# A change to a kernel

A Trainium2 kernel in Tile. Each change is traced through the code before it is run; then its result is given, and at the end why.

## The inputs

From the reference program:

~~~python
D_MODEL = 1024
BATCH = 1
SEQ = 512
DEPTH = 2
CHUNK = 64
N_META = 16
Q_BLOCK = 128
EPS = 1e-6
N_BRANCH = 4
CONV_W = D_MODEL // 4
CONV_K = 3
MLSTM_HEADS = 4
MLSTM_HEAD_DIM = D_MODEL // 16
MLSTM_W = MLSTM_HEADS * MLSTM_HEAD_DIM
S5_GROUP_CH = 16
S5_W = D_MODEL // 4
S5_GROUPS = S5_W // S5_GROUP_CH
S5_STATE = 64
S5_DT_MIN = 1e-3
S5_DT_MAX = 1e-1
S5_C_SCALE = 0.5
MLA_HEADS = 8
MLA_NOPE = 64
MLA_ROPE = 32
MLA_V = 64
MLA_Q_LORA = 3 * D_MODEL // 8
MLA_KV_LORA = D_MODEL // 4
ROPE_THETA = 10000.0
MLA_W = MLA_HEADS * MLA_V
BRANCH_WIDTHS = (CONV_W, MLSTM_W, S5_W, MLA_W)
MIX_W = CONV_W + MLSTM_W + S5_W + MLA_W
D_FF = 4 * D_MODEL
IN_SPLITS = (
    N_BRANCH * D_MODEL,
    CONV_W, CONV_W, CONV_W,
    MLSTM_W, MLSTM_W, MLSTM_W, MLSTM_W,
    MLSTM_HEADS, MLSTM_HEADS,
    S5_W,
    MLA_Q_LORA, MLA_KV_LORA, MLA_ROPE,
)
IN_W = sum(IN_SPLITS)
kernel_name = "chunk_causal_gated_hybrid_encoder"
~~~

The reference program's inputs, by name, type and shape:

~~~text
x: float32 [1, 512, 1024]
meta: float32 [16, 1024]
norm_gains: float32 [2, 4, 1024]
w_in: float32 [2, 1024, 6824]
conv_w: float32 [2, 3, 256]
mlstm_gate_b: float32 [2, 8]
mlstm_norm: float32 [2, 256]
s5_a_re: float32 [2, 16, 64]
s5_a_im: float32 [2, 16, 64]
s5_log_step: float32 [2, 16]
s5_b_re: float32 [2, 16, 64, 16]
s5_b_im: float32 [2, 16, 64, 16]
s5_c_re: float32 [2, 16, 16, 64]
s5_c_im: float32 [2, 16, 16, 64]
s5_d: float32 [2, 256]
s5_glu: float32 [2, 256, 512]
mla_q_norm: float32 [2, 384]
mla_kv_norm: float32 [2, 256]
mla_w_uq: float32 [2, 384, 768]
mla_w_ukv: float32 [2, 256, 1024]
w_branch: float32 [2, 1280, 1024]
w_out: float32 [2, 1024, 1024]
mlp_w1: float32 [2, 1024, 4096]
mlp_w2: float32 [2, 4096, 1024]
~~~

## The kernel

This version passes the check below. Parts that the changes do not touch are left out, as marked.

~~~python
import math
from contextlib import ExitStack
import numpy as np
import concourse.bass as bass
import concourse.tile as tile
from concourse import mybir
from concourse._compat import with_exitstack
F32 = mybir.dt.float32
F32R = mybir.dt.float32r
I32 = mybir.dt.int32
AF = mybir.ActivationFunctionType
ALU = mybir.AluOpType
AX = mybir.AxisListType
DEPTH = 2
D = 1024
META = 16
T = 528
TS = (0, 16, 144, 272, 400, 528)
CUT = 272
HALF = ((0, CUT), (CUT, T))
LAST = ((META, CUT), (CUT, T))
EPS = 1e-6
NEG = -1e30
NC = 132
TWO_PI_1 = 6.28125
TWO_PI_2 = 0.0019353071795864769
MAGIC = 12582912.0
SC = 96 ** -0.5
U_IN = 0
U_UKV = U_IN + 54
U_GLU = U_UKV + 2
U_BR = U_GLU + 1
U_OUT = U_BR + 10
U_W1 = U_OUT + 8
U_W2 = U_W1 + 32
NU = U_W2 + 32
U_UQ = NU
RAW = 3
NSLOT = 32
SLOT = 4 * CUT
P_NG, P_CW, P_GB, P_MN = 0, 32, 38, 39
P_ARE, P_AIM, P_LS = 41, 49, 57
P_QN, P_KN, P_DT = 65, 68, 70
NPAR = 78
C_ID, C_TRI, C_MASK, C_BONE = 0, 128, 256, 260
NCST = 262
class Model:
    GRAIN = 16
    def __init__(self):
        self.base, self.seen, self.rings = {}, {}, {}
    def opened(self, t, tag, bufs):
        ring = self.rings.setdefault(tag, [])
        at = 0.0
        if len(ring) >= bufs:
            at = float(self.seen[ring.pop(0)][1].max())
        ring.append(t.name)
        w = math.prod(t.shape[1:])
        self.seen[t.name] = (w, np.full((2, 4, -(-w // self.GRAIN)), at))
    def cells(self, ap):
        m = self.seen.get(ap.name)
        if m is None:
            return None
        dims = [tuple(d) for d in ap.ap]
        p0, f0 = divmod(ap.offset, m[0])
        span = sum((n - 1) * s for s, n in dims[1:])
        g = self.GRAIN
        return m[1][:, p0 // 32:(p0 + dims[0][1] - 1) // 32 + 1, f0 // g:(f0 + span) // g + 1]
    def issue(self, eng, cost, out, ins, lat, fresh=True):
        o, t = self.cells(out), eng.t
        cs = [c for c in map(self.cells, ins) if c is not None]
        for c in cs:
            t = max(t, float(c[0].max()))
        if o is not None and fresh:
# ... lines 74 to 81 left out
    def dma(self, out, in_):
        o, i = self.cells(out), self.cells(in_)
        t = self.queue
        if i is not None:
            t = max(t, float(i[0].max()))
        if o is not None:
            t = max(t, float(o[1].max()))
        self.queue = t + math.prod(out.shape) * 4 / 360e3
        if i is not None:
            np.maximum(i[1], self.queue + 2.0, out=i[1])
        if o is not None:
            o[:] = self.queue + 2.0
    last = queue = 0.0
class Pool:
    def __init__(self, pool, bufs, model):
        self.pool, self.bufs, self.model = pool, bufs, model
    def tile(self, shape, dtype, tag=None, name=None, bufs=None):
        bufs = bufs or self.bufs
        k = {} if tag is None else {"tag": tag, "bufs": bufs}
        t = self.pool.tile(shape, dtype, name=name, **k)
        self.model.opened(t, tag or name, bufs)
        return t
class Engine:
    def __init__(self, eng, model, cost, note):
        self.eng, self.model, self.cost, self.note, self.t = eng, model, cost, note, 0.0
    def __getattr__(self, name):
        f = getattr(self.eng, name)
        def call(*a, **k):
            out = k.get("out", a[0] if a else None)
            ins = [x for x in a[1:] + tuple(k.values()) if hasattr(x, "offset") and x is not out]
            n = math.prod((k["in_"] if name == "tensor_reduce" else out).shape[1:])
            self.model.issue(self, self.cost(name, n), out, ins, 0.13)
            i = f(*a, **k)
            if self.note:
                self.note(i)
            return i
        return call
class Tensor:
    def __init__(self, eng, model, note):
        self.eng, self.model, self.note, self.t = eng, model, note, 0.0
    def matmul(self, out, lhsT, rhs, start, stop):
        n = math.prod(rhs.shape[1:])
        cost = 0.006 + max(0.21, n / 600.0) if rhs.dtype == F32 else 0.002 + max(0.053, n / 2400.0)
        self.model.issue(self, cost, out, (lhsT, rhs), 0.21, start)
        i = self.eng.matmul(out, lhsT=lhsT, rhs=rhs, start=start, stop=stop)
        if self.note:
            self.note(i)
    def transpose(self, out, in_, identity):
        self.model.issue(self, 0.11, out, (in_, identity), 0.21)
        i = self.eng.transpose(out, in_, identity)
        if self.note:
            self.note(i)
def dve_cost(name, n):
    if name == "reciprocal":
        return 0.07 + 0.0062 * n
    return 0.07 + n * (0.00065 if name in ("tensor_copy", "tensor_scalar") else 0.00104)
def act_cost(name, n):
    return 0.09 + 0.00083 * n
@with_exitstack
def trunk(ctx, tc, xT, wall, wuq, par, s5bc, cst, rot, augq, augk, out, dbg=None):
    nc = tc.nc
    note = getattr(dbg, "note", None)
    model = Model()
    PE = Tensor(nc.tensor, model, note)
    V = Engine(nc.vector, model, dve_cost, note)
    S = Engine(nc.scalar, model, act_cost, note)
    def pool(name, bufs, **k):
        return Pool(ctx.enter_context(tc.tile_pool(name=name, bufs=bufs, **k)), bufs, model)
    cp = pool(name="cp", bufs=1)
    big = pool(name="big", bufs=1)
    wraw = pool(name="wraw", bufs=RAW)
    whi = pool(name="whi", bufs=3)
    wlo = pool(name="wlo", bufs=3)
    tp = pool(name="tp", bufs=2)
    wk = pool(name="wk", bufs=5)
    sm = pool(name="sm", bufs=2)
    mmp = pool(name="mmp", bufs=3, space=bass.MemoryType.PSUM)
    mxp = pool(name="mxp", bufs=3, space=bass.MemoryType.PSUM)
    acp = pool(name="acp", bufs=2, space=bass.MemoryType.PSUM)
    dr = ctx.enter_context(tc.tile_pool(name="dr", bufs=1, space=bass.MemoryType.DRAM))
    ctx.enter_context(tc.manual_schedule())
    def mm_t():
        return mmp.tile([128, 512], F32, tag="mm", name="mm")
    def mx_t():
        return mxp.tile([128, 512], F32, tag="mx", name="mx")
    def ac_t():
        return acp.tile([128, 512], F32, tag="ac", name="ac")
    def wk_t():
        return wk.tile([128, T], F32, tag="wk", name="wk")
    def tq():
        return tp.tile([128, CUT], F32, tag="tq", name="tq", bufs=6)
    def gt_t():
        return tp.tile([128, CUT], F32, tag="gt", name="gt", bufs=2)
    def acc_t(n):
        return tp.tile([128, CUT], F32, tag="acc", name="acc", bufs=3)[:, :n]
    free = list(range(NSLOT))
    class Slot:
        def __init__(self):
            assert free, "no slot is free"
            self.id = free.pop(0)
            self.t = big.tile([128, SLOT], F32, tag=f"H{self.id}", name=f"H{self.id}")
            self.hs = [self]
        def v(self, o, a, n):
            return self.t[:, o:o + a * n].rearrange("p (a n) -> p a n", n=n)
    def release(*xs):
        for x in xs:
            free.extend(s.id for s in x.hs)
    class Wide:
        def __init__(self, n=8):
            self.hs = [Slot() for _ in range(-(-n // 2))]
            self.t = [s.v(0, 2, T) for s in self.hs]
        def at(self, m, c0, c1):
            return self.t[m // 2][:, m % 2, c0:c1]
    class Tok:
        def __init__(self):
            self.hs = [Slot() for _ in range(4)]
            self.t = [s.v(0, 4, HALF[i // 2][1] - HALF[i // 2][0]) for i, s in enumerate(self.hs)]
        def at(self, m, c0, c1):
            i = c0 // CUT
            return self.t[2 * i + m // 4][:, m % 4, c0 - HALF[i][0]:c1 - HALF[i][0]]
        def drop(self, i):
            free.extend(s.id for s in self.hs[2 * i:2 * i + 2])
    def r(ap):
        return ap.bitcast(F32R)
    cs = cp.tile([128, NCST], F32, name="cs")
    pr = cp.tile([128, DEPTH, NPAR], F32, name="pr")
    ones = cp.tile([128, 128], F32, name="ones")
    zeros = cp.tile([4, 1], F32, name="zeros")
    ident = cs[:, C_ID:C_ID + 128]
    tri = cs[:, C_TRI:C_TRI + 128]
    pk = cp.tile([128, T], F32, name="pk")
    hspill = dr.tile([128, 8, T], F32, name="hspill")
    def tt(out, a, b, op):
        V.tensor_tensor(out=out, in0=a, in1=b, op=op)
    def ts(out, a, s1, op0, s2=None, op1=None):
        if op1 is None:
            V.tensor_scalar(out=out, in0=a, scalar1=s1, scalar2=None, op0=op0)
        else:
            V.tensor_scalar(out=out, in0=a, scalar1=s1, scalar2=s2, op0=op0, op1=op1)
    def stt(out, a, s, b, op0, op1):
        V.scalar_tensor_tensor(out=out, in0=a, scalar=s, in1=b, op0=op0, op1=op1)
    def dma(out, in_):
        model.dma(out, in_)
        nc.sync.dma_start(out=out, in_=in_)
    def act(out, a, func, **k):
        S.activation(out=out, in_=a, func=func, **k)
    def copy(out, a, scale=1.0):
        act(out, a, AF.Copy, scale=scale)
    def vcopy(out, a):
        V.tensor_copy(out, a)
    def split(hi, lo, x):
        copy(r(hi), x)
        tt(r(lo), x, hi, ALU.subtract)
    def rsqrt(v, n, rows=128):
        y = sm.tile([128, 8], F32, tag="rs_y", name="rs_y", bufs=4)[:rows, :n]
        t = sm.tile([128, 8], F32, tag="rs_t", name="rs_t", bufs=4)[:rows, :n]
# ... lines 238 to 248 left out
    def exp_exact(out, x, shape):
        def w(tag):
            t = sm.tile([128, 20], F32, tag=tag, name=tag, bufs=1)
            return t[:, :math.prod(shape)].rearrange("p (a b) -> p a b", b=shape[1])
# ... lines 253 to 263 left out
    def chunks_of(n):
        return [(0, 0), (128, 0)] + ([(n - 128, 384 - n)] if n > 256 else [])
    def col_sums(acc, n):
        ps = mx_t()
        ch = chunks_of(n)
        for i, (o, _) in enumerate(ch):
            PE.matmul(ps[:, i:i + 1], lhsT=acc[:, o:o + 128], rhs=ones[:, 0:1], start=True, stop=True)
        return ps[:, :len(ch)]
    def rows_of(y, n):
        dg = tq()
        pb = mx_t()
        for i, (o, skip) in enumerate(chunks_of(n)):
            a, b = o + skip, o + 128
            ts(dg[:, a:b], ident[:, skip:], y[:, i:i + 1], ALU.mult)
        for i, (o, skip) in enumerate(chunks_of(n)):
            a, b = o + skip, o + 128
            PE.matmul(pb[:, a:b], lhsT=ones, rhs=dg[:, a:b], start=True, stop=True)
        return pb[:, :n]
    def sumsq(acc, src, first, scale=1.0):
        if first:
            act(acc, src, AF.Square, scale=scale)
        else:
            sq = tq()[:, :acc.shape[1]]
            act(sq, src, AF.Square, scale=scale)
            tt(acc, acc, sq, ALU.add)
    def rnorm(acc, n, inv):
        ps = col_sums(acc, n)
        m = ps.shape[1]
        v = sm.tile([128, 4], F32, tag="cn_v", name="cn_v", bufs=4)[:, :m]
        ts(v, ps, inv, ALU.mult, EPS, ALU.add)
        return (yield from rsqrt(v, m))
    def prod(ps, terms, first=True, fin=True):
        n = len(terms)
        for i, t in enumerate(terms):
            triple(ps, t, first and i == 0, fin and i == n - 1)
            if i % 4 == 3:
                tick()
    def triple(ps, term, first, fin):
        wh, wl, xh, xl = term
        PE.matmul(ps, lhsT=wh, rhs=xh, start=first, stop=False)
        PE.matmul(ps, lhsT=wh, rhs=xl, start=False, stop=False)
        PE.matmul(ps, lhsT=wl, rhs=xh, start=False, stop=fin)
    def sweep(pss, ws, xh, xl, c0, c1):
        ts_ = [terms(w, 0, 8, xh, xl, c0, c1) for w in ws]
        for k in range(8):
            for ps, t in zip(pss, ts_):
                triple(ps, t[k], k == 0, k == 7)
            tick()
    def banks(n):
        return [mm_t()[:, :n] for _ in range(3)] + [ac_t()[:, :n]]
    def terms(w, off, nk, xh, xl, c0, c1):
        hi, lo = w
        return [(hi[:, off + k * 128:off + k * 128 + 128], lo[:, off + k * 128:off + k * 128 + 128],
                 r(xh(k, c0, c1)), r(xl(k, c0, c1))) for k in range(nk)]
    gens = []
    SLACK = 2.5
    def spawn(g):
        e = [g, 0.0]
        gens.append(e)
        return e
    def step(e):
        model.last = PE.t
        try:
            x = next(e[0])
            e[1] = {0: PE.t, "w": PE.t + 0.01}.get(x, model.last)
        except StopIteration:
            gens.remove(e)
    def tick():
        while True:
            ran = False
            for e in list(gens):
                if e in gens and e[1] <= PE.t and max(V.t, S.t) < PE.t + SLACK:
                    step(e)
                    ran = True
            if not ran:
                return
    def room(n):
        spins = 0
        while len(free) < n:
            spins += 1
            assert spins < 100000, "the slots do not suffice"
            PE.t = max(PE.t, min(e[1] for e in gens))
            for e in list(gens):
                if e in gens and e[1] <= PE.t:
                    step(e)
    def drain(*es):
        spins = 0
        while any(e in gens for e in es):
            spins += 1
            assert spins < 100000, "side work is stuck"
            PE.t = max(PE.t, min(e[1] for e in es if e in gens))
            for e in es:
                if e in gens:
                    step(e)
            for e in list(gens):
                if e not in es and e in gens and e[1] <= PE.t and max(V.t, S.t) < PE.t + SLACK:
                    step(e)
    order, extra = [], {}
    for l in range(DEPTH):
        def br(b, u):
            return sum([[U_IN + 22 + b * 8 + m] + ([u + m // 4] if m % 4 == 0 else []) for m in range(8)], [])
        a = [U_IN + i for i in (15, 16) + tuple(range(15))]
        a += br(0, U_BR) + [U_GLU] + br(2, U_BR + 4) + [U_IN + i for i in (20, 21, 17, 18, 19)]
        a += [U_UKV, U_UKV + 1, U_UQ + 2, U_UQ, U_UQ + 1] + br(1, U_BR + 2)
        a += [U_IN + 46 + m for m in range(8)] + [U_BR + 6 + m for m in range(4)]
        a += [U_OUT + m for m in range(8)]
        for d in range(2):
            a += [U_W1 + d * 16 + m for m in range(16)] + [U_W2 + d * 16 + m for m in range(16)]
        order += [(l, u) for u in a]
    raws, units = {}, {}
    ptr = [0, 0, 0]
    look = [1]
    def load():
        if ptr[0] < len(order):
            l_, u = order[ptr[0]]
            ap, n = (wuq[l_, u - U_UQ], 768) if u >= U_UQ else (wall[l_, u], 1024)
            raw = wraw.tile([128, 1024], F32, tag="raw", name="raw")
            dma(raw[:, :n], ap)
            raws[ptr[0]] = (raw, n)
            ptr[0] += 1
    def cut():
        raw, n = raws.pop(ptr[1])
        key = order[ptr[1]]
        if key in extra:
            hi, lo = extra.pop(key)
        else:
            hi = whi.tile([128, 1024], F32R, tag="hi", name="hi")
            lo = wlo.tile([128, 1024], F32R, tag="lo", name="lo")
        copy(hi[:, :n], raw[:, :n])
        tt(lo[:, :n], raw[:, :n], hi[:, :n].bitcast(F32), ALU.subtract)
        units[ptr[1]] = (hi, lo)
        ptr[1] += 1
        load()
    def W(l_, u):
        assert order[ptr[2]] == (l_, u), (order[ptr[2]], l_, u)
        while ptr[1] <= min(ptr[2] + look[0], len(order) - 1):
            cut()
        ptr[2] += 1
        return units.pop(ptr[2] - 1)
    def ahead(n):
        if ptr[1] < min(ptr[2] + n, len(order)):
            cut()
    def place(keys):
        hs = []
        for key in keys:
            hs += [Slot(), Slot()]
            extra[key] = tuple(r(s.t[:, :1024]) for s in hs[-2:])
        return hs
    def gain(l, gi, m):
        return pr[:, l, P_NG + gi * 8 + m:P_NG + gi * 8 + m + 1]
    def scaled(l, gi, m, h, XH, XL, c0, c1):
        a, hi = h.at(m, c0, c1), XH.at(m, c0, c1)
        copy(r(hi), a, scale=gain(l, gi, m))
        stt(r(XL.at(m, c0, c1)), a, gain(l, gi, m), hi, ALU.mult, ALU.subtract)
    def squares(h, c0, c1):
        acc = acc_t(c1 - c0)
        for m in range(8):
            sumsq(acc, h.at(m, c0, c1), m == 0)
            if m % 2:
                yield 0
        yield
        return acc
    def stat_rows(acc, c0, c1, R):
        y = yield from rnorm(acc, c1 - c0, 1.0 / D)
        yield
        copy(R[:, c0:c1], rows_of(y, c1 - c0))
    def stat_keep(h, c0, c1, keep):
        acc = yield from squares(h, c0, c1)
        y = yield from rnorm(acc, c1 - c0, 1.0 / D)
        vcopy(keep[:, :y.shape[1]], y)
    def chain(l, gi, h, y, acc, c0, c1, keep=None, nxt=None, stat=False, store=False, then=None):
# ... lines 435 to 437 left out
        else:
            ps = col_sums(acc, n)
            m = ps.shape[1]
            q = sm.tile([128, 4], F32, tag="ch_q", name="ch_q")[:, :m]
            v = sm.tile([128, 4], F32, tag="ch_v", name="ch_v")[:, :m]
# ... lines 443 to 452 left out
        P = rows_of(rr, n)
        yield 0
        new = acc_t(n) if stat else None
        held = {}
# ... lines 457 to 479 left out
    def conv(l, c, u, y, cb, yh, yl):
        yield
        def cw(k):
            return pr[:, l, P_CW + c * 3 + k:P_CW + c * 3 + k + 1]
        ts(y, u[:, 0:T], cw(0), ALU.mult)
        stt(y, u[:, 1:T + 1], cw(1), y, ALU.mult, ALU.add)
        yield 0
        stt(y, u[:, 2:T + 2], cw(2), y, ALU.mult, ALU.add)
        tt(y, y, cb, ALU.mult)
        yield 0
        split(yh.at(c, 0, T), yl.at(c, 0, T), y)
    def s20(tag):
        return sm.tile([128, 5, 4], F32, tag=tag, name=tag, bufs=1)
    def spread(col, nq, nqt):
        rl = tq()[0:nq, :128 * nqt]
        vcopy(rl.rearrange("p (t d) -> p t d", d=64), col.unsqueeze(2).to_broadcast([nq, 2 * nqt, 64]))
        pb = mx_t()
        for t in range(nqt):
            PE.matmul(pb[:, t * 128:t * 128 + nq], lhsT=rl[:, t * 128:t * 128 + 128],
                      rhs=ident[0:nq, 0:nq], start=True, stop=True)
        return pb
    def mlstm(l, last, qk, vx, ox, ym, ready):
# ... lines 502 to 573 left out
        for q0, q1 in ([] if last else [(0, META)]) + [(META, T)]:
            for p in range(2):
                kts = [kt for kt in range(5) if TS[kt] < q1]
                for kt in kts:
                    steps.append((q0, q1, p, kt, kt == kts[0], kt == kts[-1]))
        tails, held = [], []
        def tail(num, q0, q1, p):
# ... lines 581 to 598 left out
            ab = sm.tile([128, 8], F32, tag="m_ab", name="m_ab")[0:nq, :2 * nqt]
            dc = sm.tile([128, 8], F32, tag="m_dc", name="m_dc")[0:nq, :2 * nqt]
            v = sm.tile([128, 8], F32, tag="m_v", name="m_v")[0:nq, :2 * nqt]
# ... lines 602 to 628 left out
                yield 0
            release(*zs)
        def pv(st, Ps, num):
            q0, q1, p, kt, first, fin = st
            nk, s0 = TS[kt + 1] - TS[kt], max(q0, TS[kt])
            for i in range(2):
                PE.matmul(num[i][:, s0 - q0:q1 - q0], lhsT=vt[p][0:nk, kt, 64 * i:64 * i + 128],
                          rhs=Ps[i][0:nk, :q1 - s0], start=first, stop=fin)
            if fin:
                held.append(1)
                tails.append(spawn(tail(num, q0, q1, p)))
                step(tails[-1])
        prev, num = None, None
        for st in steps:
            q0, q1, p, kt, first, fin = st
            k0, k1 = TS[kt], TS[kt + 1]
            nk, s0 = k1 - k0, max(q0, k0)
            n = q1 - s0
            if first and prev is not None:
                pv(*prev)
                prev = None
                while held:
                    yield "w"
            Sp = [mx_t()[0:nk, :n] for _ in range(2)]
            for i in range(2):
                PE.matmul(Sp[i], lhsT=qk.at(2 + p, k0, k1)[64 * i:64 * i + 64],
                          rhs=qk.at(p, s0, q1)[64 * i:64 * i + 64], start=True, stop=True)
            if prev is not None:
                pv(*prev)
            if first:
                num = [ac_t(), ac_t()]
            Ps = []
            for i in range(2):
                h = 2 * p + i
                b = Gc[0:nk, kt, h:h + 1]
                Dt, Pt = wk_t()[0:nk, :n], wk_t()[0:nk, :n]
                o = 0
                if s0 == k0:
                    o = min(128, n)
                    md = tp.tile([128, 128], F32, tag="md", name="md")[0:nk, :o]
                    tt(md, mb.at(h, s0, s0 + o)[0:nk], tri[0:nk, :o], ALU.add)
                    act(Dt[:, :o], md, AF.Exp, bias=b)
                if o < n:
                    act(Dt[:, o:n], mb.at(h, s0 + o, q1)[0:nk], AF.Exp, bias=b)
                tt(Pt, Sp[i], Dt, ALU.mult)
                Ps.append(Pt)
            prev = (st, Ps, num)
            yield
        pv(*prev)
        while any(t in gens for t in tails):
            yield "w"
        release(mb, *vs)
    sp = {}
    def s5_params():
        def p16(nm):
            sp[nm] = cp.tile([128, DEPTH, 8], F32, name=f"s5_{nm}")
            return sp[nm]
        dt, mag, th, k, co, si, t1, t2 = (p16(x) for x in ("dt", "mag", "th", "k", "co", "si", "t1", "t2"))
        are, aim = pr[:, :, P_ARE:P_ARE + 8], pr[:, :, P_AIM:P_AIM + 8]
        exp_exact(dt, pr[:, :, P_LS:P_LS + 8], (DEPTH, 8))
        tt(th, are, dt, ALU.mult)
        exp_exact(mag, th, (DEPTH, 8))
        yield 0
        tt(th, aim, dt, ALU.mult)
        ts(k, th, 1.0 / (2 * math.pi), ALU.mult, MAGIC, ALU.add)
        ts(k, k, MAGIC, ALU.subtract)
        stt(th, k, -TWO_PI_1, th, ALU.mult, ALU.add)
        stt(th, k, -TWO_PI_2, th, ALU.mult, ALU.add)
        ts(th, th, math.pi, ALU.min, -math.pi, ALU.max)
        act(si, th, AF.Sin)
        stt(k, th, -1.0, th, ALU.mult, ALU.max)
        ts(k, k, -1.0, ALU.mult, math.pi / 2, ALU.add)
        act(co, k, AF.Sin)
        yield
        lre = sp["lre"] = cp.tile([128, 4, DEPTH, 8], F32, name="s5_lre")
        lim = sp["lim"] = cp.tile([128, 4, DEPTH, 8], F32, name="s5_lim")
        rre = sp["rre"] = cp.tile([128, 3, DEPTH, 8], F32, name="s5_rre")
        rim = sp["rim"] = cp.tile([128, 3, DEPTH, 8], F32, name="s5_rim")
        def cmul(ore, oim, are, aim, bre, bim):
            tt(t1, are, bre, ALU.mult)
            tt(t2, aim, bim, ALU.mult)
            tt(ore, t1, t2, ALU.subtract)
            tt(t1, are, bim, ALU.mult)
            tt(t2, aim, bre, ALU.mult)
            tt(oim, t1, t2, ALU.add)
# ... lines 714 to 742 left out
    def a3(t, o, a, n):
        return t[:, o:o + a * n].rearrange("p (a n) -> p a n", n=n)
    def s5_group(l, gp, u4, yt, ready, fill):
# ... lines 746 to 749 left out
        RC, IR, GR, IN, BB, BX = (h.t for h in hs)
# ... lines 751 to 763 left out
        def p16(o):
            return a3(bc, o, 4, 16)
        def kq(t, o, k):
            return t[:, o:o + k * 64].rearrange("p (k a n) -> p k a n", a=4, n=16)
        def lam(t, k):
            return t[:, 0:k, l, p0:p0 + 4].unsqueeze(3).to_broadcast([128, k, 4, 16])
        def cm(ore, oim, are, aim, lre, lim, t1, t2):
            tt(t1, are, lre, ALU.mult)
            tt(t2, aim, lim, ALU.mult)
            tt(ore, t1, t2, ALU.subtract)
            tt(t1, are, lim, ALU.mult)
            tt(t2, aim, lre, ALU.mult)
            tt(oim, t1, t2, ALU.add)
# ... lines 777 to 898 left out
        def fill():
            for tau in range(4):
                for a in range(4):
                    src = su.t[0][32 * a:32 * a + 32].rearrange("p g (c t) -> p g c t", t=4)[:, :, :, tau]
                    copy(u4g[32 * tau:32 * tau + 32, :, a, :], src)
                yield 0
            release(su)
# ... lines 906 to 915 left out
    def lora_norm(l, raw, nk, y, gcol, inv, halves):
        for c0, c1 in halves:
            acc = acc_t(c1 - c0)
            for i in range(nk):
                sumsq(acc, raw.at(i, c0, c1), i == 0)
            yield
            R = rows_of((yield from rnorm(acc, c1 - c0, inv)), c1 - c0)
            for i in range(nk):
                xn = tq()[:, :c1 - c0]
                stt(xn, raw.at(i, c0, c1), pr[:, l, gcol + i:gcol + i + 1], R, ALU.mult, ALU.mult)
                split(y.at(i, c0, c1), y.at(nk + i, c0, c1), xn)
            yield 0
        release(raw)
    def rope(src, p0, np_, c0, c1, cosT, sinT):
        n = c1 - c0
        sw, t1 = tq()[p0:p0 + np_, :n], tq()[p0:p0 + np_, :n]
        V.stream_shuffle(sw, src, mask=list(range(16, 32)) + list(range(16)))
        tt(t1, src, cosT[p0:p0 + np_, c0:c1], ALU.mult)
        tt(sw, sw, sinT[p0:p0 + np_, c0:c1], ALU.mult)
        return t1, sw
    def pair(y, i):
        return lambda m, c0, c1: y[i][m // 2].at(m % 2, c0, c1)
    def mla_attn(last, q3, k3_, vv, yq, heads):
        steps = [(p, j) for p in range(4) for j in range(1 if last else 0, 5)]
        ot = [None]
        def scores(p, j):
            q0, q1 = TS[j], TS[j + 1]
            nq, kend = q1 - q0, TS[j + 1]
            banks = [mx_t(), mx_t()]
            pm = mx_t() if j == 4 else None
            segs = []
            for i in range(2):
                h = 2 * p + i
                s = [(banks[i][0:nq, 0:kend], 0, kend)] if j < 4 else \
                    [(banks[i][0:nq, 0:512], META, T), (pm[0:nq, i * 16:i * 16 + 16], 0, META)]
                for ap, a, b in s:
                    PE.matmul(ap, lhsT=q3.at(h, q0, q1)[0:100], rhs=k3_.at(h, a, b)[0:100], start=True, stop=True)
                segs.append(s)
            mxv = sm.tile([128, 4], F32, tag="a_mx", name="a_mx")[0:nq]
            for i in range(2):
                V.tensor_reduce(out=mxv[:, i:i + 1], in_=segs[i][0][0], axis=AX.X, op=ALU.max)
            if j == 4:
                V.tensor_reduce(out=mxv[:, 2:4], in_=pm[0:nq, 0:32].rearrange("p (i n) -> p i n", n=16),
                                axis=AX.X, op=ALU.max)
                tt(mxv[:, 0:2], mxv[:, 0:2], mxv[:, 2:4], ALU.max)
            ts(mxv[:, 0:2], mxv[:, 0:2], -SC, ALU.mult)
            sums = sm.tile([128, 4], F32, tag="a_sm", name="a_sm")[0:nq]
            Ps = []
            for i in range(2):
                Pt = wk_t()
                for si, (ap, a, b) in enumerate(segs[i]):
                    act(Pt[0:nq, a:b], ap, AF.Exp, bias=mxv[:, i:i + 1], scale=SC,
                        accum_out=sums[:, 2 * si + i:2 * si + i + 1])
                Ps.append(Pt)
            if j == 4:
                tt(sums[:, 0:2], sums[:, 0:2], sums[:, 2:4], ALU.add)
            V.reciprocal(out=sums[:, 0:2], in_=sums[:, 0:2])
            for i in range(2):
                ts(Ps[i][0:nq, :kend], Ps[i][0:nq, :kend], sums[:, i:i + 1], ALU.mult)
            return p, j, Ps
        def flip(p, j, Ps):
            nq = TS[j + 1] - TS[j]
            ptm = mx_t()
            tm = tp.tile([16, 256], F32, tag="tm", name="tm").rearrange("p (i n) -> p i n", n=128)
            for i in range(2):
                PE.transpose(ptm[0:16, i * 128:i * 128 + nq], Ps[i][0:nq, 0:16], ident[0:nq, 0:nq])
            tk = []
            for i in range(2):
                t = None
                if j:
                    pt = mx_t()
                    for kt in range(1, j + 1):
                        PE.transpose(pt[:, (kt - 1) * 128:kt * 128], Ps[i][0:nq, TS[kt]:TS[kt + 1]], ident)
                    t = wk_t()
                    copy(t[:, :128 * j], pt[:, :128 * j])
                tk.append(t)
            copy(tm[:, :, :nq], ptm[0:16, 0:256].rearrange("p (i n) -> p i n", n=128)[:, :, :nq])
            return p, j, tm, tk
        def pv(p, j, tm, tk):
            nq = TS[j + 1] - TS[j]
            if j == 0:
                o_t, oc = mx_t(), 0
            else:
                if j == 1:
                    ot[0] = ac_t()
                o_t, oc = ot[0], (j - 1) * 128
            for i in range(2):
                h = 2 * p + i
                for kt in range(j + 1):
                    rhs = tm[:, i, :nq] if kt == 0 else tk[i][:, (kt - 1) * 128:kt * 128]
                    nk = TS[kt + 1] - TS[kt]
                    PE.matmul(o_t[64 * i:64 * i + 64, oc:oc + nq], lhsT=vv[kt][0:nk, h * 64:h * 64 + 64],
                              rhs=rhs, start=(kt == 0), stop=(kt == j))
            if j in (0, 4):
                c0, c1 = (META, T) if j else (0, META)
                split(pair(yq, 0)(p, c0, c1), pair(yq, 1)(p, c0, c1), o_t[:, :c1 - c0])
        a, b = None, None
        for st in steps + [None, None]:
            if b is not None:
                pv(*b)
            if st is not None:
                while heads[0] <= st[0] or (len(yq[0]) <= st[0] // 2 and len(free) < 2):
                    yield "w"
                if len(yq[0]) <= st[0] // 2:
                    for y in yq:
                        y.append(Wide(2))
            b = flip(*a) if a is not None else None
            yield
            a = scores(*st) if st is not None else None
            yield
    dma(pr, par)
    load()
    h3 = Wide()
    for m in range(8):
        dma(h3.at(m, 0, CUT), xT[:, m, 0:CUT])
    load()
    dma(cs, cst)
    load()
    for m in range(8):
        dma(h3.at(m, CUT, T), xT[:, m, CUT:T])
    V.memset(ones, 1.0)
    V.memset(zeros, 0.0)
    XH, XL = Tok(), Tok()
    keep = [cp.tile([128, 4], F32, name=f"keep{i}") for i in range(2)]
    stats = [None, None]
    def rows_then(c, c0, c1):
        def then(acc):
            stats[c] = spawn(stat_rows(acc, c0, c1, R))
        return then
    def start(c, c0, c1):
        for m in range(8):
            scaled(0, 0, m, h3, XH, XL, c0, c1)
            yield 0
        acc = yield from squares(h3, c0, c1)
        stats[c] = spawn(stat_rows(acc, c0, c1, R))
    R = tp.tile([128, T], F32, tag="R", name="R", bufs=1)
    chains = [spawn(start(0, *HALF[0]))]
    drain(*chains)
    chains.append(spawn(start(1, *HALF[1])))
    for l in range(DEPTH):
        last = l == DEPTH - 1
        QH = LAST if last else HALF
        xh, xl = XH.at, XL.at
        pend = []
        def flush(n):
            while len(pend) > n or (pend and stats[pend[0][0]] and stats[pend[0][0]] not in gens):
                c, f = pend.pop(0)
                drain(chains[c])
                drain(stats[c])
                f()
        first = [15, 16] + list(range(15))
        LAG = 6
        look[0] = 1
        lagh = place([(l, U_IN + first[j]) for j in range(3, LAG + 1)])
        su, yt = Wide(2), Wide(2)
        done = [0] * 17
        made = {}
        def take(name, n):
            if name not in made:
                room(-(-n // 2))
                made[name] = Wide(n)
            return made[name]
        def evac(i, ps, c0, c1):
            Rr = R[:, c0:c1]
            if i >= 15:
                tt(su.at(i - 15, c0, c1), ps, Rr, ALU.mult)
            elif i == 0:
                tt(pk[:, c0:c1], ps, Rr, ALU.mult)
                ts(pk[:, c0:c1], pk[:, c0:c1], pr[:, l, P_GB:P_GB + 1], ALU.add)
            elif i <= 4:
                d = take("qk", 4).at(i - 1, c0, c1)
                if i <= 2:
                    tt(d, ps, Rr, ALU.mult)
                else:
                    stt(d, ps, 0.125, Rr, ALU.mult, ALU.mult)
            elif i <= 6:
                tt(take("v", 2).at(i - 5, c0, c1), ps, Rr, ALU.mult)
            elif i <= 8:
                d = take("o", 2).at(i - 7, c0, c1)
                tt(d, ps, Rr, ALU.mult)
                act(d, d, AF.Tanh, scale=0.5)
                ts(d, d, 0.5, ALU.mult, 0.5, ALU.add)
            else:
                c, k = (i - 9) // 3, (i - 9) % 3
                cc = take("cc", 2).at(c, c0, c1)
                if "u" not in made:
                    room(1)
                    made["u"] = Slot()
# ... lines 1104 to 1112 left out
        def unit(w, i, c):
            c0, c1 = HALF[c]
            ps = mm_t()[:, :c1 - c0]
            prod(ps, terms(w, 0, 8, xh, xl, c0, c1))
            pend.append((c, lambda: evac(i, ps, c0, c1)))
            flush(2)
            tick()
        def begin(c):
            c0, c1 = HALF[c]
            drain(chains[c])
            pss = banks(c1 - c0)
            sweep(pss, ws, xh, xl, c0, c1)
            for j in range(4):
                pend.append((c, lambda j=j: evac(first[j], pss[j], c0, c1)))
            flush(4 if c == 0 else 0)
        y5, ym = [None], [None]
        ws = []
        if l:
            ws = [W(l, U_IN + first[j]) for j in range(4)]
            begin(0)
        for j in range(len(ws), LAG):
            ws.append(W(l, U_IN + first[j]))
            unit(ws[j], first[j], 0)
        e_s5 = spawn(s5(l, su, yt, y5, lambda: done[15] == 2 and done[16] == 2))
        if l:
            begin(1)
        for j in range(4 if l else 0, LAG):
            unit(ws[j], first[j], 1)
        e_cv, e_ml = [], None
        for j in range(LAG, 17):
            w = W(l, U_IN + first[j])
            for c in range(2):
                unit(w, first[j], c)
            if j == LAG:
                flush(0)
                release(*lagh)
                look[0] = 2
                if l:
                    release(FF)
                    for i in range(4):
                        dma(hspill[:, 2 * i:2 * i + 2], h3.t[i])
                release(h3)
            if first[j] == 8:
                flush(0)
                e_ml = spawn(mlstm(l, last, made["qk"], made["v"], made["o"], ym, lambda: True))
            if first[j] in (11, 14):
                flush(0)
                c = (first[j] - 11) // 3
                if c == 0:
                    room(2)
                    yc = Wide(2), Wide(2)
                e_cv.append(spawn(conv(l, c, made["u"].v(0, 2, T + 2)[:, c], made["cc"].at(c, 0, T),
                                       made["cb"].at(c, 0, T), *yc)))
        look[0] = 1
        drain(*e_cv)
        release(made["cc"], made["u"], made["cb"])
        room(4)
        mg = Wide()
        def gate(w, dst_of):
            for i, (c0, c1) in enumerate(QH):
                ps = mm_t()[:, :c1 - c0]
                prod(ps, terms(w, 0, 8, xh, xl, c0, c1))
                g = dst_of(i)
                tt(g, ps, R[:, c0:c1], ALU.mult)
                act(g, g, AF.Tanh, scale=0.5)
                tick()
        def branch(b, hi, lo, nk, ubase, per, gates=None):
            w = None
            for m in range(8):
                if gates is None:
                    gt = [gt_t()[:, :c1 - c0] for c0, c1 in QH]
                    gate(W(l, U_IN + 22 + b * 8 + m), lambda i: gt[i])
                else:
                    gt = [gates.at(m, c0, c1) for c0, c1 in QH]
                if m % per == 0:
                    w = W(l, ubase + m // per)
                for i, (c0, c1) in enumerate(QH):
                    ps = mm_t()[:, :c1 - c0]
                    prod(ps, terms(w, (m % per) * nk * 128, nk, hi, lo, c0, c1))
                    d = mg.at(m, c0, c1)
                    if b == 0:
                        stt(d, gt[i], 1.0, ps, ALU.add, ALU.mult)
                    else:
                        t = tq()[:, :c1 - c0]
                        stt(t, gt[i], 1.0, ps, ALU.add, ALU.mult)
                        tt(d, d, t, ALU.add)
                    tick()
        branch(0, yc[0].at, yc[1].at, 2, U_BR, 4)
        release(*yc)
        drain(e_s5)
        w = W(l, U_GLU)
        room(2)
        ys = Wide(2), Wide(2)
        for m in range(2):
            for c0, c1 in QH:
                n = c1 - c0
                pg, pa = mm_t()[:, :n], mm_t()[:, :n]
                prod(pg, terms(w, (2 + m) * 256, 2, y5[0][0].at, y5[0][1].at, c0, c1))
                prod(pa, terms(w, m * 256, 2, y5[0][0].at, y5[0][1].at, c0, c1))
                sg = gt_t()[:, :n]
                act(sg, pg, AF.Tanh, scale=0.5)
                ts(sg, sg, 0.5, ALU.mult, 0.5, ALU.add)
                y = tq()[:, :n]
                tt(y, sg, pa, ALU.mult)
                split(ys[0].at(m, c0, c1), ys[1].at(m, c0, c1), y)
                tick()
        release(*y5[0])
        branch(2, ys[0].at, ys[1].at, 2, U_BR + 4, 4)
        look[0] = 2
        release(*ys)
        room(8)
        rawq, rawk, cqn, kvn = Wide(3), Wide(2), Wide(6), Wide(4)
        for i, halves in ((3, HALF), (4, HALF), (0, QH), (1, QH), (2, QH)):
            w = W(l, U_IN + 17 + i)
            for c0, c1 in halves:
                ps = mm_t()[:, :c1 - c0]
                prod(ps, terms(w, 0, 8, xh, xl, c0, c1))
                tt(rawq.at(i, c0, c1) if i < 3 else rawk.at(i - 3, c0, c1), ps, R[:, c0:c1], ALU.mult)
                tick()
            if i == 4:
                e_nk = spawn(lora_norm(l, rawk, 2, kvn, P_KN, 1.0 / 256, HALF))
        e_nq = spawn(lora_norm(l, rawq, 3, cqn, P_QN, 1.0 / 384, QH))
        drain(e_ml)
        release(made["qk"], made["o"])
        drain(e_nk)
        room(12)
        q3, k3_ = Wide(), Wide()
        hv = [Slot() for _ in range(4)]
        vv = [hv[i // 2].t[:, 512 * (i % 2):512 * (i % 2) + 512] for i in range(5)]
        cosT, sinT = (hv[3].t[:, T * i:T * i + T] for i in range(2))
        for i in range(4):
            dma(q3.t[i][96:100], augq[:, 2 * i:2 * i + 2])
            dma(k3_.t[i][96:100], augk[:, 2 * i:2 * i + 2])
        dma(cosT, rot[0])
        dma(sinT, rot[1])
        def keys():
            for c0, c1 in HALF:
                t1, sw = rope(pk[64:96, c0:c1], 64, 32, c0, c1, cosT, sinT)
                tt(pk[96:128, c0:c1], t1, sw, ALU.add)
                yield 0
            for i in range(4):
                for j in range(2):
                    dma(k3_.t[i][64:96, j], pk[96:128, :])
        e_k = spawn(keys())
# ... lines 1257 to 1265 left out
        for i in range(5):
            n = TS[i + 1] - TS[i]
            ps = mm_t()
            prod(ps[0:n, :], [(r(kvn.at(k, TS[i], TS[i + 1])), r(kvn.at(2 + k, TS[i], TS[i + 1])),
                               hi[:, k * 512:k * 512 + 512], lo[:, k * 512:k * 512 + 512])
                              for k in range(2)])
            copy(vv[i][0:n], ps[0:n, :])
            tick()
        drain(e_k, e_nq)
        release(kvn)
        yq, heads = ([], []), [0]
        for u in (2, 0, 1):
            w = W(l, U_UQ + u)
            for j in range(2):
                for c0, c1 in QH:
                    n = c1 - c0
                    ps = mm_t()[:, :n]
                    prod(ps, terms(w, j * 384, 3, cqn.at, lambda k, a, b_: cqn.at(3 + k, a, b_), c0, c1))
                    if u < 2:
                        m = 2 * u + j
                        copy(q3.at(2 * m, c0, c1)[0:64], ps[0:64])
                        vcopy(q3.at(2 * m + 1, c0, c1)[0:64], ps[64:128])
                    else:
                        xr = tq()[:, :n]
                        copy(xr, ps)
                        t1, sw = rope(xr, 0, 128, c0, c1, cosT, sinT)
                        tt(t1, t1, sw, ALU.add)
                        for i in range(4):
                            copy(q3.at(4 * j + i, c0, c1)[64:96], t1[32 * i:32 * i + 32])
                    tick()
                if u < 2:
                    heads[0] += 1
            if u == 2:
                e_at = spawn(mla_attn(last, q3, k3_, vv, yq, heads))
        release(cqn)
        look[0] = 1
        branch(1, ym[0][0].at, ym[0][1].at, 2, U_BR + 2, 4)
        release(*ym[0])
        look[0] = 2
        room(4)
        gm = Wide()
        for m in range(8):
            gate(W(l, U_IN + 46 + m), lambda i: gm.at(m, *QH[i]))
        release(XH, XL)
        drain(e_at)
        release(q3, k3_, *hv)
        branch(3, pair(yq, 0), pair(yq, 1), 4, U_BR + 6, 2, gates=gm)
        release(gm, *yq[0], *yq[1])
        h3 = Wide()
        for i in range(4):
            dma(h3.t[i], (hspill if l else xT)[:, 2 * i:2 * i + 2])
        MH, ML = Tok(), Tok()
        for c0, c1 in QH:
            for m in range(8):
                split(MH.at(m, c0, c1), ML.at(m, c0, c1), mg.at(m, c0, c1))
        release(mg)
        Y = Wide()
        accs = [acc_t(c1 - c0) for c0, c1 in QH]
        look[0] = 1
        lagh = place([(l, U_OUT + m) for m in range(5, 8)])
        def outp(m, c, w):
            c0, c1 = QH[c]
            ps = mm_t()[:, :c1 - c0]
            prod(ps, terms(w, 0, 8, MH.at, ML.at, c0, c1))
            copy(Y.at(m, c0, c1), ps, scale=0.5)
            sumsq(accs[c], ps, m == 0, scale=0.5)
            tick()
        XH, XL = Tok(), Tok()
        xh, xl = XH.at, XL.at
        def to_mlp(c):
            c0, c1 = QH[c]
            return chain(l, 1, h3, Y, accs[c], c0, c1, nxt=(l, 2, XH, XL))
        ws = []
        for m in range(8):
            ws.append(W(l, U_OUT + m))
            outp(m, 0, ws[m])
            if m < 5:
                outp(m, 1, ws[m])
        ea = spawn(to_mlp(0))
        for m in range(5, 8):
            ahead(3)
            outp(m, 1, ws[m])
        release(MH, ML, *lagh)
        eb = spawn(to_mlp(1))
        hid = [(Tok(), Tok())]
        lagh = place([(l, U_W1 + m) for m in range(3, LAG + 1)])
        def up(m, c, w):
            c0, c1 = QH[c]
            ps = mm_t()[:, :c1 - c0]
            prod(ps, terms(w, 0, 8, xh, xl, c0, c1))
            relu2(m, c, ps)
            tick()
        def relu2(m, c, ps):
            c0, c1 = QH[c]
            hh, hl = hid[m % 16 // 8]
            t = gt_t()[:, :c1 - c0]
            act(t, ps, AF.Relu)
            hi = hh.at(m % 8, c0, c1)
            act(r(hi), t, AF.Square)
            tt(t, t, t, ALU.mult)
            tt(r(hl.at(m % 8, c0, c1)), t, hi, ALU.subtract)
        def begin_up(c):
            c0, c1 = QH[c]
            pss = banks(c1 - c0)
            sweep(pss, ws, xh, xl, c0, c1)
            for m in range(4):
                relu2(m, c, pss[m])
        ws = [W(l, U_W1 + m) for m in range(4)]
        drain(ea)
        spawn(stat_keep(h3, *QH[0], keep[0]))
        begin_up(0)
        for m in range(4, LAG):
            ws.append(W(l, U_W1 + m))
            up(m, 0, ws[m])
        drain(eb)
        spawn(stat_keep(h3, *QH[1], keep[1]))
        begin_up(1)
        for m in range(4, LAG):
            up(m, 1, ws[m])
        for m in range(LAG, 16):
            w = W(l, U_W1 + m)
            if m == 8:
                release(Y, *lagh)
                look[0] = 2
                hid.append((Tok(), Tok()))
            for c in range(2):
                up(m, c, w)
        FF = Wide()
        def down(d, m, c, w, first=True, fin=True, ps=None):
            c0, c1 = QH[c]
            n = c1 - c0
            ps = ps if ps is not None else mm_t()[:, :n]
            for kg in range(2):
                prod(ps, terms(w[kg], 0, 8, hid[kg][0].at, hid[kg][1].at, c0, c1), kg == 0, kg == 1)
            a = FF.at(m, c0, c1)
            if d == 0:
                copy(a, ps)
            else:
                tt(a, ps, a, ALU.add)
                sumsq(accs[c], a, m == 0)
            tick()
        for m in range(8):
            w = [W(l, U_W2 + m * 2 + kg) for kg in range(2)]
            for c in range(2):
                down(0, m, c, w)
        for m in range(16):
            w = W(l, U_W1 + 16 + m)
            for c in range(2):
                up(m, c, w)
        release(XH, XL)
        look[0] = 1
        lagh = place([(l, U_W2 + 16 + u) for u in range(12, 16)])
        accs = [acc_t(c1 - c0) for c0, c1 in QH]
        ws = []
        for m in range(8):
            ws.append([W(l, U_W2 + 16 + m * 2 + kg) for kg in range(2)])
            down(1, m, 0, ws[m])
            if m < 6:
                down(1, m, 1, ws[m])
        for hh in hid:
            for t in hh:
                t.drop(0)
        if not last:
            XH, XL = Tok(), Tok()
            xh, xl = XH.at, XL.at
            R = tp.tile([128, T], F32, tag="R", name="R", bufs=1)
            stats = [None, None]
            def to_next(c):
                c0, c1 = QH[c]
                return chain(l, 3, h3, FF, accs[c], c0, c1, keep=keep[c], nxt=(l + 1, 0, XH, XL),
                             stat=True, then=rows_then(c, c0, c1))
        else:
            def to_next(c):
                c0, c1 = QH[c]
                return chain(l, 3, h3, FF, accs[c], c0, c1, keep=keep[c], store=True)
        chains = [spawn(to_next(0))]
        for m in range(6, 8):
            if not last:
                ahead(3)
            down(1, m, 1, ws[m])
        for hh in hid:
            for t in hh:
                t.drop(1)
        release(*lagh)
        if not last:
            ahead(3)
        chains.append(spawn(to_next(1)))
    drain(*chains)
def pack(i):
# ... lines 1455 to 1459 left out
    L = w_in.shape[0]
# ... lines 1461 to 1469 left out
    def units(w, km, mt):
        return w.reshape(L, km, 128, mt, 128).transpose(0, 3, 2, 1, 4).reshape(L, mt, 128, km * 128)
    def group(u, n):
        L_, m, p, c = u.shape
        return u.reshape(L_, m // n, n, p, c).transpose(0, 1, 3, 2, 4).reshape(L_, m // n, p, n * c)
# ... lines 1475 to 1489 left out
    def fm(v, n):
        return v.reshape(L, n, 128).transpose(2, 0, 1)
    def gp(v):
        return v.reshape(L, 8, 2, 64).transpose(2, 3, 0, 1).reshape(128, L, 8)
    def gph(v):
        return v.reshape(L, 2, 4, 2, 64, 16).transpose(0, 1, 3, 4, 2, 5).reshape(L, 2, 128, 64)
# ... lines 1496 to 1513 left out
    a["rot"] = np.stack([np.tile(np.concatenate([cos, cos]), (4, 1)),
                         np.tile(np.concatenate([-sin, sin]), (4, 1))])
# ... lines 1516 to 1528 left out
_INS = ("xT", "wall", "wuq", "par", "s5bc", "cst", "rot", "augq", "augk")
def kernel(**inputs):
# ... lines 1531 to 1535 left out
    for name in _INS:
        a = np.ascontiguousarray(packed[name])
        arrays[f"in_{name}"] = a
        args.append(nc.dram_tensor(f"in_{name}", a.shape, mybir.dt.from_np(a.dtype), kind="ExternalInput").ap())
    args.append(nc.dram_tensor("out_y", (128, 8, 512), F32, kind="ExternalOutput").ap())
# ... lines 1541 to 1546 left out
~~~

## The check

Each version is built for the chip and then run in the instruction-level simulator with its race detector on. The run must end, and the outputs must be finite and agree with the reference within bounds. A version can fail by a data race, a semaphore race, a deadlock, NaN or inf, wrong values, a read of memory that it has not written, or a refusal by the build. The simulator fills memory that was never written with NaN and refuses most reads of bytes that still belong to an earlier tile. Tile gives a tile its slot at its first write; tiles of one tag take their slots in the order in which the code first writes them, while other ready work may be reordered; a deadlock over slots is found when the kernel is built. The race detector takes semaphore waits and drains, with what follows from them, as order. Queue order serves between TensorE's matmuls and transposes, except in the row-tile case below; on another engine it does not order a compute instruction's write after an earlier compute instruction's read, whatever the distance. It also counts as data races, when nothing orders them, two engines on one PSUM bank and 32-partition quadrant, reads included; two matmuls from different row tiles of one tiling mode into one bank and quadrant; and two Pool instructions in which different Q7 cores both read or both write the same 16 partitions, the cores being counted from each operand's start partition. A wait on an engine's compute instruction covers its earlier compute instructions. Most reads of SBUF or PSUM bytes last written under another tensor's name are refused, padding included.

## Change 1, to the kernel above

~~~diff
--- before.py
+++ after.py
@@ -35,7 +35,7 @@
 U_W2 = U_W1 + 32
 NU = U_W2 + 32
 U_UQ = NU
-RAW = 3
+RAW = 2
 NSLOT = 32
 SLOT = 4 * CUT
 P_NG, P_CW, P_GB, P_MN = 0, 32, 38, 39
@@ -150,10 +150,10 @@
     cp = pool(name="cp", bufs=1)
     big = pool(name="big", bufs=1)
     wraw = pool(name="wraw", bufs=RAW)
-    whi = pool(name="whi", bufs=3)
-    wlo = pool(name="wlo", bufs=3)
+    whi = pool(name="whi", bufs=4)
+    wlo = pool(name="wlo", bufs=4)
     tp = pool(name="tp", bufs=2)
-    wk = pool(name="wk", bufs=5)
+    wk = pool(name="wk", bufs=4)
     sm = pool(name="sm", bufs=2)
     mmp = pool(name="mmp", bufs=3, space=bass.MemoryType.PSUM)
     mxp = pool(name="mxp", bufs=3, space=bass.MemoryType.PSUM)
@@ -372,7 +372,7 @@
         order += [(l, u) for u in a]
     raws, units = {}, {}
     ptr = [0, 0, 0]
-    look = [1]
+    look = [2]
     def load():
         if ptr[0] < len(order):
             l_, u = order[ptr[0]]
@@ -661,17 +661,17 @@
             for i in range(2):
                 h = 2 * p + i
                 b = Gc[0:nk, kt, h:h + 1]
-                Dt, Pt = wk_t()[0:nk, :n], wk_t()[0:nk, :n]
+                Dt = wk_t()[0:nk, :n]
                 o = 0
                 if s0 == k0:
                     o = min(128, n)
-                    md = tp.tile([128, 128], F32, tag="md", name="md")[0:nk, :o]
+                    md = tp.tile([128, 128], F32, tag="md", name="md", bufs=1)[0:nk, :o]
                     tt(md, mb.at(h, s0, s0 + o)[0:nk], tri[0:nk, :o], ALU.add)
                     act(Dt[:, :o], md, AF.Exp, bias=b)
                 if o < n:
                     act(Dt[:, o:n], mb.at(h, s0 + o, q1)[0:nk], AF.Exp, bias=b)
-                tt(Pt, Sp[i], Dt, ALU.mult)
-                Ps.append(Pt)
+                tt(Dt, Sp[i], Dt, ALU.mult)
+                Ps.append(Dt)
             prev = (st, Ps, num)
             yield
         pv(*prev)
@@ -976,7 +976,7 @@
         def flip(p, j, Ps):
             nq = TS[j + 1] - TS[j]
             ptm = mx_t()
-            tm = tp.tile([16, 256], F32, tag="tm", name="tm").rearrange("p (i n) -> p i n", n=128)
+            tm = tp.tile([16, 256], F32, tag="tm", name="tm", bufs=1).rearrange("p (i n) -> p i n", n=128)
             for i in range(2):
                 PE.transpose(ptm[0:16, i * 128:i * 128 + nq], Ps[i][0:nq, 0:16], ident[0:nq, 0:nq])
             tk = []
@@ -1065,7 +1065,6 @@
                 f()
         first = [15, 16] + list(range(15))
         LAG = 6
-        look[0] = 1
         lagh = place([(l, U_IN + first[j]) for j in range(3, LAG + 1)])
         su, yt = Wide(2), Wide(2)
         done = [0] * 17
@@ -1146,7 +1145,6 @@
             if j == LAG:
                 flush(0)
                 release(*lagh)
-                look[0] = 2
                 if l:
                     release(FF)
                     for i in range(4):
@@ -1163,7 +1161,6 @@
                     yc = Wide(2), Wide(2)
                 e_cv.append(spawn(conv(l, c, made["u"].v(0, 2, T + 2)[:, c], made["cc"].at(c, 0, T),
                                        made["cb"].at(c, 0, T), *yc)))
-        look[0] = 1
         drain(*e_cv)
         release(made["cc"], made["u"], made["cb"])
         room(4)
@@ -1218,7 +1215,6 @@
                 tick()
         release(*y5[0])
         branch(2, ys[0].at, ys[1].at, 2, U_BR + 4, 4)
-        look[0] = 2
         release(*ys)
         room(8)
         rawq, rawk, cqn, kvn = Wide(3), Wide(2), Wide(6), Wide(4)
@@ -1298,10 +1294,8 @@
             if u == 2:
                 e_at = spawn(mla_attn(last, q3, k3_, vv, yq, heads))
         release(cqn)
-        look[0] = 1
         branch(1, ym[0][0].at, ym[0][1].at, 2, U_BR + 2, 4)
         release(*ym[0])
-        look[0] = 2
         room(4)
         gm = Wide()
         for m in range(8):
@@ -1321,7 +1315,6 @@
         release(mg)
         Y = Wide()
         accs = [acc_t(c1 - c0) for c0, c1 in QH]
-        look[0] = 1
         lagh = place([(l, U_OUT + m) for m in range(5, 8)])
         def outp(m, c, w):
             c0, c1 = QH[c]
@@ -1386,7 +1379,6 @@
             w = W(l, U_W1 + m)
             if m == 8:
                 release(Y, *lagh)
-                look[0] = 2
                 hid.append((Tok(), Tok()))
             for c in range(2):
                 up(m, c, w)
@@ -1413,7 +1405,6 @@
             for c in range(2):
                 up(m, c, w)
         release(XH, XL)
-        look[0] = 1
         lagh = place([(l, U_W2 + 16 + u) for u in range(12, 16)])
         accs = [acc_t(c1 - c0) for c0, c1 in QH]
         ws = []
~~~

### Trace

1. The diff, in order.
- `RAW = 2`: pool `wraw`, tag `raw`, 3 slots to 2.
- `whi`/`wlo` go to 4 slots each; `wk` goes from 5 to 4.
- `look = [2]`: `W` cuts two units ahead from the start.
- mlstm: `Pt` is dropped, `Dt` is multiplied in place and kept in `Ps`; `md` gets one slot.
- flip: `tm` gets one slot.
- All later `look[0] = 1` and `look[0] = 2` lines go, so the lookahead is 2 throughout.

2. Space. Per partition, `hi` and `lo` add 2 x 4096 = 8192 B. Taken away are raw 4096, wk 2112, md 512 and tm 1024, together 7744 B. Net growth is 448 B. Printed parts:
- big: 32 x 1088 x 4 = 139264
- whi + wlo: 32768
- raw: 8192
- wk: 8448
- tp: tq 6528 + gt 2176 + acc 3264 + md 512 + tm 1024 + R 2112 = 15616

These give 204288 B. The printed cp tiles add about 5.7 KB. The Trainium skill's SBUF page puts usable space at about 208 KiB, 212992 B. Roughly 3 KB remains for `sm`, whose tiles are 16 to 80 B each. Some `sm` tags are in left-out lines, so the total cannot be formed; the growth is small.

3. Does the longer lookahead steal a held weight at a layer's start? `place` puts first[3..6] in extra slots; units 0, 1, 2 use the ring. W(5) cuts through unit 7, which takes the fourth ring slot. W(6) cuts unit 8 into unit 0's slot, and both halves of unit 0 were issued before. Four slots cover it.

4. The other held groups.
- OUT: 5..7 are extra, 0..4 in the ring and read at once. W(OUT 7) cuts only W1 1, and `ahead(3)` stops at `ptr[2] + 3`, so W1 3 is not cut before `place` names it. W1 7 takes the slot of OUT 4, already read.
- Final W2: 12..15 are extra. A pair 2m, 2m+1 is held while 2m+2 and 2m+3 are cut: four slots.
- Layer end: after the last W, `ptr[1] = ptr[2] + 2`, and `ahead(3)` adds one, so first[0..2] are cut and first[3] waits for `place`.

No key is cut too early.

5. mlstm in place. `tt(Dt, Sp[i], Dt, ALU.mult)` has one PSUM input and one SBUF input, legal on VectorE, with identical input and output patterns. Both `act` calls cover [0:o] and [o:n], so every byte is written first. `pv(*prev)` is issued before the new `Dt` tiles. Two tiles are held and two filled: four slots.

6. mla_attn and `wk`. The loop runs `pv(*b)`, `flip(*a)`, `scores`. The peak is Ps(a) 2 plus tk 2. The next Ps takes the slots of Ps(a), whose transposes were issued in `flip`. Four slots suffice. For `tm`, `pv(*b)` reads the old tile before `flip` writes the new one. `md` is read by its own `act` before the next write. All three close.

7. Raw ring. Three literal `load()` calls precede the loop, and each `cut()` ends in `load()`. So after cut(i), raws i+1, i+2 and i+3 are outstanding. With 3 slots, load i+3 took the slot of raw i, just cut. With 2 slots it takes the slot of raw i+1, which frees only when cut(i+1) has run its `copy` on ScalarE and `tt` on VectorE. Every `dma` goes out on `nc.sync`. The kernel enters `tc.manual_schedule()`, so each engine issues its instructions in the order written, and a held load holds what stands behind it on that queue.

8. Does the start already cycle? Queue: par, load 0, h3 first half, load 1, cs, load 2 (held for cut 0), h3 second half. `drain(*chains)` runs only start(0), which needs par and the first half; `rows_of` needs cs, which is ahead of load 2. Then W(0) issues cuts 0, 1, 2 before any tick can run start(1). Cut 0 needs raw 0 only, so load 2 proceeds, then the second half. No cycle here.

9. Other printed DMAs.
- augq, augk and rot stand behind a load held for the next cut. Their readers come later; lines before the value loop are left out and presumably hold W(U_UKV).
- k3_ rows 64:96 wait for the cut in W(U_UQ + 2), which is issued before attention.
- h3's reload waits for W(OUT 0), and chain reads h3 later.
- hspill at j = 6 waits for cut 9, the first act of j = 7.

Each is released by a cut that stands ahead of its reader.

10. The remaining input is `s5bc`. No printed line loads it, yet s5_group reads it through `p16` as `bc`, so its load is in left-out lines. The left-out stretches where it can stand are in the S5 generators, and `e_s5` is spawned after W(5). At layer 0, W(5) has cut unit 7, and load 10 is held for cut 8. Cut 8 comes only in W(6), after `for j in range(4 if l else 0, LAG): unit(ws[j], first[j], 1)`: six units of 24 matmuls at about 0.11 us, some 16 us of ticks that step the S5 generator.

11. If the `bc` DMA and its first VectorE reader both fall in that window, the cycle is: the reader waits for the DMA, the DMA stands behind load 10 on the sync queue, load 10 waits for cut 8, and cut 8's `tt` stands behind the reader on VectorE. The same shape arises at layer 1 (`begin(1)` and units 4, 5) and in `drain(e_s5)`, which makes no cut. The exact line of the DMA is left out, so this is likely but not certain.

12. Weighing. The weight rings, in-place product and single-slot tiles close with printed lines. Space is close but grows by only 448 B. The open fault is the raw ring of two under three outstanding loads: a held load blocks the shared sync queue until a later cut, and side generators that load and read between cuts can stand ahead of that cut. A slot deadlock, found at build, is the expected first failure; if the S5 load happens to be read only after a cut, the version would pass.

Verdict before the run: it deadlocks (chance of passing: 37 in 100).

### Result

The version deadlocked.

~~~text
DeadlockException: Deadlock detected!
Tile raw_817 (needed by I-818, InstDMACopy from kernel.py::225) is waiting for a slot of tag 'raw' (without tag= or offset=, a tile's tag is its name) of pool 'wraw' (bufs=2); all of that tag's slots are held by raw_451, raw_759.
Tile mm_933 (needed by I-934, InstMatmult from kernel.py::126) is waiting for a slot of tag 'mm' (without tag= or offset=, a tile's tag is its name) of pool 'mmp' (bufs=3); all of that tag's slots are held by mm_819, mm_863, mm_901.
If the tiles on a line above must be live at the same time, raise bufs= for their tag or give some of them another tag.
  line 1532, in kernel: with tile.TileContext(nc) as tc:
~~~

## Trying a fix

Step 11 found it, two windows later. The 58 ids from `raw_759` to `raw_817` fit one two-half unit, so `raw_817` is likely load 12, blocking `nc.sync` until cut 10 frees `raw_451`. Two outstanding loads suit `RAW = 2`; a third raw slot costs 4096 B.

~~~diff
--- before.py
+++ after.py
@@ -1031,5 +1031,4 @@
     load()
     dma(cs, cst)
-    load()
     for m in range(8):
         dma(h3.at(m, CUT, T), xT[:, m, CUT:T])
~~~

With two loads primed, cut(i) issues load i+2 into the slot of raw i, whose `copy` and `tt` already stand ahead of it. No raw load then waits for a later cut. The four-slot weight rings hold by count. Risks are left-out users of `wk`, now four slots, and the SBUF total, which stays 448 B above the passing version. Both look smaller than the fault removed. Chance of passing: 77 in 100.

The patched version passed the check.

The run confirms that priming two loads removes the deadlock, and that the new total of space and the four `wk` slots suffice; the patched version was not run on a chip. It does not show which DMA stood behind the held load: that link, taken over from step 11, is a guess at left-out lines. The patch cures the fault and gives up one load of prefetch. `RAW = 3` with the rest of the change would also remove the wait for a later cut, but its 4096 B bring the tiles counted in step 2 to 208384 B. With about 5.7 KB of `cp` tiles that is more than the 212992 B taken there as usable, before any `sm` tile, so by that count it needs space freed elsewhere.

## Why change 1 failed

The rule comes from the message: a `raw` tile gets a slot only when an earlier one is released. Three literal `load()` calls run before the layers and each `cut()` ends in one more, so the code keeps three loads outstanding after every cut. With two slots the newest load waits for the next cut and holds back what stands behind it on `nc.sync`. That wait is harmless where nothing ahead of the next cut needs what is held back; here something must have, and the message does not name it. Its second line shows the stall from the matmul side: `mm_933` waits for an `mm` tile that has not been released. Before the change `wraw` held three: the newest load took the slot of the unit just cut, whose `copy` and `tt` stood ahead of it, so no load waited for a later cut.

On a chip. The build stops while the instructions are being ordered, so no program exists and nothing reaches a chip.

The trace in hindsight. Step 7 decided it, by counting three outstanding raws against two slots. Steps 10 and 11 have the mechanism but place the stop at load 10, held for cut 8, during the six units without a cut. The ids speak against that place: the 308 ids between raw_451 and raw_759 do not fit between loads 8 and 9, which are one unit apart. The stop fits load 12, held for cut 10, two passes later. The passing run settles the doubts on space, the four weight slots, the in-place product and the single-slot `md` and `tm`, all of which the patched version keeps. The place of the `s5bc` DMA rested on left-out lines and remains a guess. The run showed no second fault.

To carry over. When a prefetch ring is made smaller, count the loads issued before the loop as well as the one per step. If they exceed the slots, find which later release the newest load waits for and what shares its DMA queue.
